# A change to a kernel

A Trainium2 kernel in Tile for eight cores. Each change is traced through the code before it is run; then its result is given, and at the end why.

## The inputs

From the reference program:

~~~python
D_MODEL = 1024
BATCH = 1
SEQ = 1024
DEPTH = 1
N_META = 16
CHUNK = 64
HG_HEADS = 4
HG_DK = 128
HG_DV = 128
GDN_HEADS = 4
GDN_DK = 128
GDN_DV = 128
CONV_W = 4
HG_WIDTH = HG_HEADS * HG_DK
GDN_WIDTH = GDN_HEADS * GDN_DV
D_MIX = HG_WIDTH + GDN_WIDTH
IN_COLS = 4 * HG_WIDTH + 4 * GDN_WIDTH + 2 * GDN_HEADS
EPS = 1e-6
kernel_name = "hymba_hgrn2_gated_deltanet_layer"
_drawn_inputs = setup_float32
def setup_float32(seed: int = 0) -> dict:
    key = jax.random.key(0)
    ks = jax.random.split(key, 14)
    f32 = jnp.float32
    x = jax.random.normal(ks[0], (BATCH, SEQ, D_MODEL), f32)
    meta_tokens = jax.random.normal(ks[1], (N_META, D_MODEL), f32)
    norm_w = 1.0 + 0.02 * jax.random.normal(ks[2], (DEPTH, D_MODEL), f32)
    w_in = jax.random.normal(ks[3], (DEPTH, D_MODEL, IN_COLS), f32) * D_MODEL ** -0.5
    conv_w = jax.random.normal(ks[4], (DEPTH, CONV_W, 3 * GDN_WIDTH), f32) * CONV_W ** -0.5
    hg_lb_logits = 0.5 * jax.random.normal(ks[5], (DEPTH + 1, HG_WIDTH), f32)
    hg_norm_w = 1.0 + 0.02 * jax.random.normal(ks[6], (DEPTH, HG_DV), f32)
    gdn_A_log = jnp.log(jax.random.uniform(ks[7], (DEPTH, GDN_HEADS), f32, 1.0, 16.0))
    dt = jnp.exp(jax.random.uniform(ks[8], (DEPTH, GDN_HEADS), f32, jnp.log(0.001), jnp.log(0.1)))
    gdn_dt_bias = dt + jnp.log(-jnp.expm1(-dt))
    gdn_norm_w = 1.0 + 0.02 * jax.random.normal(ks[9], (DEPTH, GDN_DV), f32)
    w_out = jax.random.normal(ks[10], (DEPTH, D_MIX, D_MODEL), f32) * D_MIX ** -0.5
    final_norm_w = 1.0 + 0.02 * jax.random.normal(ks[11], (D_MODEL,), f32)
    return {"x": x, "meta_tokens": meta_tokens, "norm_w": norm_w, "w_in": w_in, "conv_w": conv_w,
            "hg_lb_logits": hg_lb_logits, "hg_norm_w": hg_norm_w, "gdn_A_log": gdn_A_log,
            "gdn_dt_bias": gdn_dt_bias, "gdn_norm_w": gdn_norm_w, "w_out": w_out,
            "final_norm_w": final_norm_w}
def setup_float32(seed=0):
    import zlib
    import numpy as np
    out = dict(_drawn_inputs(seed))
    spreads = {}
    factors = {'norm_w': 3.43, 'hg_norm_w': 7.387, 'gdn_norm_w': 7.229, 'final_norm_w': 2.829}
    for name, (base, spread) in spreads.items():
        noise = np.random.default_rng([zlib.crc32(name.encode()), seed]).standard_normal(out[name].shape)
        drawn = base * np.exp(spread * noise) if base else spread * noise
        out[name] = __import__('jax').numpy.asarray(drawn.astype(out[name].dtype))
    for name, factor in factors.items():
        out[name] = (out[name] * factor).astype(out[name].dtype)
    return out
def setup_inputs():
    return {k: jnp.asarray(v).astype(jnp.bfloat16) for k, v in setup_float32(0).items()}
~~~

## The kernel

This version passes the check below. Parts that the changes do not touch are left out, as marked.

~~~python
import numpy as np
from concourse import mybir, bass
from concourse.libnrt import PhysicalAddress, get_dma_mask_from_physical, logical_to_physical_core_id
ACT = mybir.ActivationFunctionType
ALU = mybir.AluOpType
BF = mybir.dt.bfloat16
F32 = mybir.dt.float32
U16 = mybir.dt.uint16
NEG = -30000.0
SET_SILU = "silu_and_others"
SET_LNEXP = "natural_log_exp_and_others"
SET_EXP = "exp_and_others"
T = 528
NT = 264
EPS = 1e-6
def input_shard_spec():
    return {}
def _rank_target(arm, rank):
    l = arm.logical
    t = logical_to_physical_core_id(l - l % 8 + rank, arm.node_id_4)
    pa = PhysicalAddress.from_phys(t, node_id=arm.node_id_4)
    return pa.pnc, pa.rid, get_dma_mask_from_physical(arm.pa.phys, t)
# ... lines 23 to 55 left out
def kernel(tc, ins, outs):
    with tc.manual_schedule():
        _kernel(tc, ins, outs)
def _kernel(tc, ins, outs):
    nc = tc.nc
    out = outs[0]
    V, S, G, PE, SP = nc.vector, nc.scalar, nc.gpsimd, nc.tensor, nc.sync
# ... lines 63 to 67 left out
    with ExitStack() as es:
# ... lines 69 to 71 left out
        psM = es.enter_context(tc.psum_pool(name="psM", bufs=4))
        def sb(name, shape, dt=BF):
            return P1.tile(shape, dt, name=name)
        def psb(name):
            return psP.tile([128, 512], F32, name=name, tag="b")
        def ps(name, shape=(128, 512), dt=F32):
            return psM.tile(list(shape), dt, name=name, tag="m")
        cw = cb_np.shape[1]
        CB = sb("CB", [128, cw])
        CF = sb("CF", [128, 24], F32)
        def C(k):
            o, n = off[k]
            return CB[:, o:o + n]
        ident = C("ident")
# ... lines 86 to 98 left out
        S.dma_start(out=CB[:, 0:n0], in_=cb_d[:, 0:n0])
        S.dma_start(out=xp[16:32, :], in_=x[0, 496:512, :])
# ... lines 101 to 107 left out
        wraw = {}
        def load_w(name, base, t=None):
            if t is None:
                t = sb("w_" + name, [128, 8, 128])
            wraw[name] = t
            SP.dma_start(out=t[:, :, 0:128], in_=w_in[0, :, bass.ds(j128 + base, 128)].rearrange("(k p) c -> p k c", p=128))
        def load_x(i):
            SP.dma_start(out=xt[i][:], in_=x[0, bass.ds(half * 512 + 128 * i, 128), :])
# ... lines 116 to 144 left out
        for nm in ("gk", "gq", "gv"):
# ... lines 146 to 152 left out
        AT = sb("AT", [128, 4, 128])
        gout = sb("gout", [128, 7, 1024])
        LV = (1, 2, 4, 8, 16, 32, 64)
# ... lines 156 to 163 left out
        def eps_rsqrt(o, ssq, n, parts):
            t = P2.tile([128, 1], F32, name="rs_t", tag="rs_t")
            S.activation(t[0:parts], ssq, ACT.Ln, scale=1.0 / n, bias=epst[0:parts])
            S.activation(o, t[0:parts], ACT.Exp, scale=-0.5)
        dg = {}
        for nm in ("gk", "gq", "gv"):
            for tap in range(4):
                dg[nm, tap] = sb("dg_%s%d" % (nm, tap), [128, 128])
        def conv_diag(nm, eng):
            g = {"gq": 0, "gk": 1, "gv": 2}[nm]
            for tap in range(4):
                c = 3 * tap + g
                eng.tensor_scalar(dg[nm, tap][:], ident, cvw[:, c:c + 1], 1.0, op0=ALU.mult, op1=ALU.mult)
# ... lines 177 to 182 left out
        RB = sb("RB", [128, T], F32)
# ... lines 184 to 186 left out
        def x_sq(i):
            xx, n = (xp, 32) if i == 0 else (xt[i - 1], 128)
            S.activation(scrA[0:n], xx[:], ACT.Square, accum_out=ssq[0:n, i:i + 1])
        def x_rs(a, b):
            t = P2.tile([128, 5], F32, name="rs_x", tag="rs_x")
            S.activation(t[:, a:b], ssq[:, a:b], ACT.Ln, scale=1.0 / 1024, bias=epst[:])
            S.activation(rs[:, a:b], t[:, a:b], ACT.Exp, scale=-0.5)
        def x_split(a, b):
            V.tensor_copy(rsb[:, 0, a:b], rs[:, a:b])
            V.tensor_tensor(rsb[:, 1, a:b], rs[:, a:b], rsb[:, 0, a:b], op=ALU.subtract)
        def x_rb(h):
            p = rbp[h] = ps("rb%d" % h)
            parts = [(0, 0, 32, selm[:]), (16, 1, 128, ident), (144, 2, 128, ident[:, 0:120])] if h == 0 else \
                [(0, 2, 128, ident[:, 120:128]), (8, 3, 128, ident), (136, 4, 128, ident)]
            for o, c, k, r in parts:
                n = r.shape[-1]
                for i in range(2):
                    PE.matmul(p[:, o:o + n], lhsT=rsb[0:k, i, c:c + 1].to_broadcast([k, 128]), rhs=r, start=(i == 0), stop=(i == 1), skip_group_check=True)
            if h == 0:
                for i in range(2):
                    PE.matmul(p[0:16, 300:301], lhsT=selm[:], rhs=rsb[0:32, i, 0:1], start=(i == 0), stop=(i == 1), skip_group_check=True)
        def x_rbc(h):
            S.copy(RB[:, h * NT:(h + 1) * NT], rbp[h][:, 0:NT])
            if h == 0:
                S.copy(rst[0:16, 4:5], rbp[0][0:16, 300:301])
        def x_tr(i):
            if i < 4:
                pt = ps("pt%d" % i, (128, 8, 128), BF)
                for k in range(8):
                    PE.transpose(pt[:, k, :], xt[i][:, k * 128:(k + 1) * 128], ident)
            else:
                pt = ps("ptp", (128, 8, 16), F32)
                for k in range(8):
                    PE.matmul(pt[:, k, :], lhsT=xp[0:32, k * 128:(k + 1) * 128], rhs=selm[:], start=True, stop=True)
            uts[i] = pt
        def x_ev(i):
            o, n = (16 + 128 * i, 128) if i < 4 else (0, 16)
            V.tensor_tensor(uT[:, :, o:o + n], uts[i][:], nwb[:].unsqueeze(2).to_broadcast([128, 8, n]), op=ALU.mult)
        def proj_half(w, p, h):
            for k in range(8):
                PE.matmul(p, lhsT=w[:, k, 0:128], rhs=uT[:, k, h * NT:(h + 1) * NT], start=(k == 0), stop=(k == 7))
        pjs = {}
        def proj_raw_pe(nm, h):
            pjs[nm, h] = ps("pj_%s%d" % (nm, h), (128, NT))
            proj_half(wraw[nm], pjs[nm, h][:], h)
        def raw_evac(nm, h):
            V.tensor_tensor(raw[nm][:, 3 + h * NT:3 + (h + 1) * NT], pjs[nm, h][:], RB[:, h * NT:(h + 1) * NT], op=ALU.mult)
        def proj_raw(nm, h):
            proj_raw_pe(nm, h)
            raw_evac(nm, h)
        cvT = {nm: sb(nm + "T", [128, T]) for nm in ("gk", "gq", "gv")}
        def conv_half(nm, h):
            pcv = ps("cv_%s%d" % (nm, h), (128, NT))
            for tap in range(4):
                PE.matmul(pcv[:], lhsT=dg[nm, tap][:], rhs=raw[nm][:, h * NT + tap:h * NT + tap + NT], start=(tap == 0), stop=(tap == 3))
            S.activation(cvT[nm][:, h * NT:(h + 1) * NT], pcv[:], ACT.Silu)
        def warm(n):
            pw_ = ps("pwarm")
            for _ in range(n):
                PE.matmul(pw_[:], lhsT=wz[:, 0:128], rhs=wz[:], start=True, stop=True)
        G.memset(ssq[:], 1.0)
        G.memset(gout[:], 0.0)
        def dummy(t, n, w=512):
            for _ in range(n):
                PE.matmul(t[:, 0:w], lhsT=wz[:, 0:128], rhs=wz[:, 0:w], start=True, stop=True)
# ... lines 252 to 314 left out
        SP.dma_start(out=xr[64:128, :], in_=x[0, bass.ds(pid * 64 + 512, 64), :])
        SP.dma_start(out=fnw[:], in_=ins["final_norm_w"][:].unsqueeze(0).to_broadcast([128, 1024]))
        chunks = [(16 + 128 * c, 128) for c in range(4)] + [(0, 16)]
        kT, qT, vgT = cvT["gk"], cvT["gq"], cvT["gv"]
        sqk = sb("sqk", [128, T])
        sqq = sb("sqq", [128, T])
        V.tensor_tensor(sqk[:], kT[:], kT[:], op=ALU.mult)
        V.tensor_tensor(sqq[:], qT[:], qT[:], op=ALU.mult)
        S.preload_act_table_set(SET_LNEXP)
# ... lines 324 to 326 left out
        fE = sb("fE", [128, T], F32)
        pvt = [psb("pv0"), psb("pv1")]
        for c in (4, 0, 1, 2, 3):
            o, n = chunks[c]
            bnk, col = (c // 2, 130 * (c % 2)) if c < 4 else (0, 260)
            for k in range(8):
                PE.matmul(pvt[bnk][0:n, col:col + 130], lhsT=uT[:, k, o:o + n], rhs=wvab[:, k, :], start=(k == 0), stop=(k == 7))
        pst = ps("pst")
        for c, (o, n) in enumerate(chunks):
            PE.matmul(pst[0:n, c:c + 1], lhsT=sqk[:, o:o + n], rhs=C("ones")[:, 0:1], start=True, stop=True)
            PE.matmul(pst[0:n, 5 + c:6 + c], lhsT=sqq[:, o:o + n], rhs=C("ones")[:, 0:1], start=True, stop=True)
        PE.matmul(pst[0:16, 16:32], lhsT=kT[:, 0:16], rhs=kT[:, 0:16], start=True, stop=True)
        aexp = sb("aexp", [128, 4], F32)
        e1 = sb("e1", [128, 2, 5], F32)
# ... lines 341 to 346 left out
        naex = sb("naex", [128, 5], F32)
        V.tensor_scalar(naex[:], aexp[:, bass.ds(jv, 1)].to_broadcast([128, 5]), -1.0, None, op0=ALU.mult)
        V.tensor_scalar(naex[:, 4:5], naex[:, 4:5], m16, None, op0=ALU.mult)
        dtm = sb("dtm", [128, 2, 1], F32)
        V.memset(dtm[:], 0.0)
        V.tensor_copy(dtm[:, 0, :], ald[:, 1, bass.ds(jv, 1)])
        YI = [[psb("Y00"), psb("Y01")], None]
        vh = sb("vh", [128, 5, 128])
        def act1(o, i, fn, **k3):
            def go():
                S.activation(o, i, fn, **k3)
            return go
        hold = {}
        def f_k():
            S.activation(kf[:], fE[:], ACT.Exp, scale=-1.0, bias=lbt[:, 3:4])
            def post():
                V.tensor_scalar(kf[:, 0:16], kf[:, 0:16], m128, None, op0=ALU.mult)
                G.tensor_copy(kh[:], kf[:])
                S.activation(lf[:], kf[:], ACT.Ln, scale=-(1.0 - 1e-7), bias=1.0)
            return [post]
        f_e = act1(fE[:], fE[:], ACT.Exp)
        f_l = act1(fE[:], fE[:], ACT.Ln, bias=1.0)
        def conv_gv(h):
            pcv = ps("cv_gv%d" % h, (128, NT))
            for tap in range(4):
                PE.matmul(pcv[:], lhsT=dg["gv", tap][:], rhs=raw["gv"][:, h * NT + tap:h * NT + tap + NT], start=(tap == 0), stop=(tap == 3))
            hold["cv", h] = pcv
            return None
        def gv_t(h):
            def go():
                o = gvE[:, h * NT:(h + 1) * NT]
                S.activation(o, hold["cv", h][:], ACT.Tanh, scale=0.5)
                return [lambda: V.scalar_tensor_tensor(vgT[:, h * NT:(h + 1) * NT], o, 1.0, hold["cv", h][:], op0=ALU.add, op1=ALU.mult)]
            return go
        def proj_unit(nm, h):
            p = ps("pj_%s%d" % (nm, h), (128, NT))
            proj_half(wraw[nm], p[:], h)
            return p
        for c in range(2):
            PE.matmul(YI[0][0][:, 128 * c:128 * c + 128], lhsT=kT[:, chunks[c][0]:chunks[c][0] + 128], rhs=kT[:, chunks[c][0]:chunks[c][0] + 128], start=True, stop=True)
        pf0 = proj_unit("f", 0)
        pf1 = proj_unit("f", 1)
        pvm = [p[:, 0:260].rearrange("p (c n) -> p c n", n=130) for p in pvt]
        for c in range(5):
            n = chunks[c][1]
            src = pvm[c // 2][:, c % 2, 128:130] if c < 4 else pvt[0][0:16, 388:390]
            V.scalar_tensor_tensor(adt[0:n, :, c:c + 1].rearrange("p a c -> p (a c)"), src, rst[0:n, c:c + 1], dtm[0:n, :, 0], op0=ALU.mult, op1=ALU.add)
        nab = sb("nab", [128, 2, 5], F32)
        V.scalar_tensor_tensor(nab[:], adt[:], -1.0, adt[:], op0=ALU.mult, op1=ALU.min)
        S.activation(e1[:], nab[:], ACT.Exp)
        S.activation(l1[:], e1[:], ACT.Ln, bias=1.0)
        V.tensor_scalar(st[:, 0:4], pst[:, 0:4], EPS, None, op0=ALU.add)
        V.tensor_scalar(st[0:16, 4:5], pst[0:16, 4:5], EPS, None, op0=ALU.add)
        V.tensor_scalar(st[:, 5:9], pst[:, 5:9], EPS, 128.0, op0=ALU.add, op1=ALU.mult)
        V.tensor_scalar(st[0:16, 9:10], pst[0:16, 9:10], EPS, 128.0, op0=ALU.add, op1=ALU.mult)
        S.activation(lnr[:], st[:], ACT.Ln)
        for c in (4, 0, 1, 2, 3):
            if c < 4:
                S.activation(vh[:, c, :], pvm[c // 2][:, c % 2, 0:128], ACT.Copy, scale=rst[:, c:c + 1])
            else:
                S.activation(vh[0:16, 4, :], pvt[0][0:16, 260:388], ACT.Copy, scale=rst[0:16, 4:5])
        gz = sb("gz", [128, 5], F32)
        gzs = sb("gzs", [128, 2, 5])
# ... lines 410 to 419 left out
        V.scalar_tensor_tensor(bst, lnr[:, 0:5], -0.5, lnb, op0=ALU.mult, op1=ALU.add)
        V.tensor_tensor(fE[:, 0:NT], pf0[:], RB[:, 0:NT], op=ALU.mult)
        V.tensor_scalar(fE[:, 0:NT], fE[:, 0:NT], 43.0, None, op0=ALU.min)
        V.tensor_scalar(lbt[:, 3:4], lbt[:, 2:3], -1.0, None, op0=ALU.mult)
        V.tensor_tensor(fE[:, NT:T], pf1[:], RB[:, NT:T], op=ALU.mult)
        for i in range(2):
            PE.matmul(pst[:, 32:37], lhsT=C("tri"), rhs=gzs[:, i, :], start=(i == 0), stop=(i == 1))
        for i in range(2):
            PE.matmul(pst[:, 37:42], lhsT=C("ones"), rhs=gzs[:, i, :], start=(i == 0), stop=(i == 1))
        proj_raw_pe("gv", 0)
        YI[1] = [psb("Y10"), psb("Y11")]
        for c in range(2, 4):
            PE.matmul(YI[1][0][:, 128 * (c - 2):128 * (c - 2) + 128], lhsT=kT[:, chunks[c][0]:chunks[c][0] + 128], rhs=kT[:, chunks[c][0]:chunks[c][0] + 128], start=True, stop=True)
        gam, gl = pst[:, 32:37], pst[:, 37:42]
        spl = sb("spl", [128, 2, 3, 5])
        V.scalar_tensor_tensor(wsk, lnr[:, 0:5], -0.5, gam, op0=ALU.mult, op1=ALU.subtract)
        V.tensor_tensor(bst, bst, gam, op=ALU.add)
# ... lines 437 to 440 left out
        V.tensor_tensor(spl[:, 1, 1:3, :], exin[:, 4:6, :], spl[:, 0, 1:3, :], op=ALU.subtract)
        V.tensor_scalar(fE[:, NT:T], fE[:, NT:T], 43.0, None, op0=ALU.min)
        f_e()
        raw_evac("gv", 0)
        gvE = sb("gvE", [128, T], F32)
        V.tensor_tensor(exin[:, 0, :], gl, wsk, op=ALU.add)
        V.tensor_copy(exin[:, 2, :], gl)
        V.tensor_scalar(lnb, lnb, -0.6931471805599453, None, op0=ALU.add)
        def YB(g, a):
            return {0: (0, 0), 128: (1, 0), 256: (1, 256), 384: (0, 256)}[a]
        def YW(c, a):
            b, o = YB(c // 2, a)
            o += 128 * (c % 2)
            return YI[c // 2][b][:, o:o + 128]
        def YG(g, a):
            b, o = YB(g, a)
            return YI[g][b][:, o:o + 256].rearrange("p (c n) -> p c n", n=128)
        def expo(p, r, q, c, mask, n=128, start=True):
            k2 = dict(skip_group_check=True)
            for i in range(2):
                PE.matmul(p, lhsT=spl[0:n, i, r, c:c + 1].to_broadcast([n, n]), rhs=ident[0:n, 0:n], start=start and i == 0, stop=False, **k2)
            if q is not None:
                expo2(p, q, c, mask, n)
        def expo2(p, q, c, mask, n=128):
            for i in range(2):
                PE.matmul(p, lhsT=ident[0:n, 0:n], rhs=spl[0:n, i, q, c:c + 1].to_broadcast([n, n]), start=False, stop=False, skip_group_check=True)
            PE.matmul(p, lhsT=ident[0:n, 0:n], rhs=C(mask)[0:n, 0:n], start=False, stop=True, skip_group_check=True)
        dec = sb("dec", [128, 5, 128], F32)
        Am = sb("Am", [128, 5, 128])
# ... lines 470 to 476 left out
        S.activation(exo[:], exin[:, 0:4, :], ACT.Exp)
        ckd, ckb, egl, beta = (exo[:, i, :] for i in range(4))
        fk_post = f_k()[0]
        conv_gv(0)
        kw = dict(start=False, stop=True, skip_group_check=True)
        WT = [P1.tile([128, 2, 128], BF, name="WT%d" % g) for g in range(2)]
        XT = [P1.tile([128, 2, 128], BF, name="XT%d" % g) for g in range(2)]
        def blk(t, b, odd):
            return t.rearrange("p c (m h n) -> p c m h n", h=2, n=b)[:, :, :, odd, :]
        def mkb(b, odd, m=2):
            v = C("inv%d" % b).rearrange("p (m h n) -> p m h n", h=2, n=b)[:, :, odd, :]
            return v.unsqueeze(1).to_broadcast([128, m, 64 // b, b])
        for g in range(2):
            a = 2 * g
            V.tensor_tensor(Am[:, a:a + 2, :], YG(g, 0), dec[:, a:a + 2, :], op=ALU.mult)
            V.tensor_tensor(blk(Zt[1][:, a:a + 2, :], 1, 0), blk(Am[:, a:a + 2, :], 1, 0), mkb(1, 0), op=ALU.mult)
            for i in range(2):
                c = a + i
                PE.matmul(YW(c, 128), lhsT=Am[:, c, :], rhs=ident, start=(i == 0), stop=True, skip_group_check=True)
            for i in range(2):
                c = a + i
                PE.matmul(YW(c, 0), lhsT=ident, rhs=Am[:, c, :], start=(i == 0), stop=True, skip_group_check=True)
                PE.matmul(YW(c, 256), lhsT=ident, rhs=ident, **kw)
            S.copy(WT[g][:], YG(g, 128))
            G.tensor_copy(XT[g][:], ident.unsqueeze(1).to_broadcast([128, 2, 128]))
        V.tensor_scalar(exo[:, 1::2, 4:5], exo[:, 1::2, 4:5], m16, None, op0=ALU.mult)
        def inv_evac(g, b):
            a = 2 * g
            if b > 1:
                V.tensor_tensor(blk(Zt[b][:, a:a + 2, :], b, 0), blk(YG(g, 0), b, 0), mkb(b, 0), op=ALU.mult)
                if b < 64:
                    S.copy(WT[g][:], YG(g, 128))
                S.copy(blk(XT[g][:], b // 2, 1), blk(YG(g, 256), b // 2, 1))
        def inv_mm(g, b):
            for i in range(2):
                c = 2 * g + i
                Z = Zt[b][:, c, :]
                if b < 64:
                    ze = Z.rearrange("p (m h n) -> p m h n", h=2, n=b)[:, :, 0, :]
                    oe = YW(c, 0).rearrange("p (m h n) -> p m h n", h=2, n=b)[:, :, 0, :]
                    PE.matmul(oe, lhsT=WT[g][:, i, :], rhs=ze, **kw)
            for i in range(2):
                c = 2 * g + i
                Z = Zt[b][:, c, :]
                if b < 32:
                    PE.matmul(YW(c, 128), lhsT=Z, rhs=WT[g][:, i, :], **kw)
                xo = XT[g][:, i, :].rearrange("p (m h n) -> p m h n", h=2, n=b)[:, :, 1, :]
                oo = YW(c, 256).rearrange("p (m h n) -> p m h n", h=2, n=b)[:, :, 1, :]
                PE.matmul(oo, lhsT=Z, rhs=xo, **kw)
        qg = sb("qg", [128, 4, 128])
        qkd = sb("qkd", [128, 4, 128])
        eq = sb("eq", [128, 4, 128])
        dec2 = sb("dec2", [128, 4, 128], F32)
        def bc(col, n, a, b):
            return col[0:n, a:b].unsqueeze(2).to_broadcast([n, b - a, 128])
        kdB = sb("kdB", [128, 5, 128])
        ukv = sb("ukv", [128, 5, 256])
        idg = sb("idg", [128, 4, 128])
        def f_pqk():
            hold["pqk"] = ps("pqk", (128, 4, 128))
            for c in range(4):
                o = chunks[c][0]
                PE.matmul(hold["pqk"][:, c, :], lhsT=kT[:, o:o + 128], rhs=qT[:, o:o + 128], start=True, stop=True)
        def f_pd2():
            p = hold["pd2"] = ps("pd2", (128, 4, 128))
            for c in range(4):
                expo(p[:, c, :], 2, None, c, None, start=(c == 0))
            return [lambda: S.activation(eq[:], p[:], ACT.Exp)]
        def f_pd2m():
            p = hold["pd2"]
            for c in range(4):
                expo2(p[:, c, :], 1, c, "nincl")
            def post():
                S.activation(dec2[:], p[:], ACT.Exp)
                G.tensor_tensor(qg[:], eq[:], qT[:, 16:T].rearrange("p (c n) -> p c n", n=128), op=ALU.mult)
            def post2():
                V.tensor_tensor(qkd[:], hold["pqk"][:], dec2[:], op=ALU.mult)
            return [post, post2]
        def f_pk():
            p = hold["pk"] = ps("pk", (128, 4, 2, 128), BF)
            for c in range(4):
                o = chunks[c][0]
                PE.transpose(p[:, c, 0, :], kT[:, o:o + 128], ident)
                PE.transpose(p[:, c, 1, :], vgT[:, o:o + 128], ident)
            return [lambda: V.tensor_tensor(ukv[:, 0:4, 0:128], p[:, :, 1, :], bc(beta, 128, 0, 4), op=ALU.mult),
                    lambda: V.tensor_tensor(ukv[:, 0:4, 128:256], p[:, :, 0, :], bc(ckb, 128, 0, 4), op=ALU.mult),
                    lambda: V.tensor_tensor(kdB[:, 0:4, :], p[:, :, 0, :], bc(ckd, 128, 0, 4), op=ALU.mult)]
        uw = sb("uw", [128, 5, 256])
        i16 = ident[0:16, 0:16]
        ZX = {b: sb("ZX%d" % b, [16, 16]) for b in (1, 2, 4, 8)}
        WXs = sb("WXs", [16, 32])
        def px_a():
            p = hold["px"] = pst[0:16, 128:512]
            expo(p[:, 48:64], 1, 0, 4, "nstrict", 16)
            def post():
                S.activation(dec[0:16, 4, 0:16], p[:, 48:64], ACT.Exp)
            def post2():
                V.tensor_tensor(Am[0:16, 4, 0:16], pst[0:16, 16:32], dec[0:16, 4, 0:16], op=ALU.mult)
                V.tensor_tensor(ZX[1][:], Am[0:16, 4, 0:16], C("inv1")[0:16, 0:16], op=ALU.mult)
            return [post, post2]
        def px_b():
            p = hold["px"]
            a = Am[0:16, 4, 0:16]
            PE.matmul(p[:, 16:32], lhsT=a, rhs=i16, start=True, stop=True, skip_group_check=True)
            PE.matmul(p[:, 0:16], lhsT=i16, rhs=a, **kw)
            PE.matmul(p[:, 32:48], lhsT=i16, rhs=i16, **kw)
            return [lambda: V.tensor_copy(WXs[:], p[:, 16:48])]
        def px_level(b):
            def go():
                p = hold["px"]
                if b < 8:
                    PE.matmul(p[:, 0:16], lhsT=WXs[:, 0:16], rhs=ZX[b][:], **kw)
                PE.matmul(p[:, 16:48], lhsT=ZX[b][:], rhs=WXs[:], **kw)
                def post():
                    if b < 8:
                        V.tensor_tensor(ZX[2 * b][:], p[:, 0:16], C("inv%d" % (2 * b))[0:16, 0:16], op=ALU.mult)
                    V.tensor_copy(WXs[:], p[:, 16:48])
                return [post]
            return go
        def px_t():
            pxt = hold["pxt"] = ps("pxt", (16, 2, 128), BF)
            PE.transpose(pxt[:, 0, :], kT[:, 0:16], ident)
            PE.transpose(pxt[:, 1, :], vgT[:, 0:16], ident)
            def post():
                V.tensor_tensor(kdB[0:16, 4:5, :], pxt[:, 0:1, :], bc(ckd, 16, 4, 5), op=ALU.mult)
                V.tensor_tensor(ukv[0:16, 4:5, 0:128], pxt[:, 1:2, :], bc(beta, 16, 4, 5), op=ALU.mult)
            return [post]
        def px_u():
            p = hold["px"]
            PE.matmul(p[:, 128:256], lhsT=WXs[:, 16:32], rhs=ukv[0:16, 4, 0:128], start=True, stop=True)
            return [lambda: V.tensor_copy(uw[0:16, 4, 0:128], p[:, 128:256])]
        Gc = sb("Gc", [128, T], F32)
        Gm = Gc[:, 16:T]
        Eiq = sb("Eiq", [128, 512])
        Qin = sb("Qin", [128, 512])
        Dk = sb("Dk", [128, T], F32)
        Eik = sb("Eik", [128, T])
        Kin = sb("Kin", [128, T])
        KinT = sb("KinT", [128, 5, 128])
        Dl = {b: sb("Dl%d" % b, [128, 512], F32) for b in (64, 32, 16)}
        El = {b: sb("El%d" % b, [128, 512]) for b in (64, 32, 16)}
        X = {b: sb("X%d" % b, [128, 512]) for b in (64, 32, 16)}
        Dd = sb("Dd", [128, 512], F32)
        Edq = sb("Edq", [128, 512])
        Edk = sb("Edk", [128, 512])
        Qd = sb("Qd", [128, 512])
        Kd = sb("Kd", [128, 512])
        cdec = sb("cdec", [128, 4], F32)
        cc = sb("cc", [128, 4], F32)
        def vw(t, b):
            return t.rearrange("p (c n) -> p c n", n=b)
        def hb(t, b):
            return t.rearrange("p (c h n) -> p c h n", h=2, n=b)
        def hg_scan():
            V.tensor_tensor_scan(Gc[:, 0:272], smask[:, 0:272], lf[:, 0:272], 0.0, op0=ALU.mult, op1=ALU.add)
        def hg_scan2():
            V.tensor_tensor_scan(Gc[:, 272:T], smask[:, 272:T], lf[:, 272:T], 0.0, op0=ALU.mult, op1=ALU.add)
            G.tensor_tensor(vw(Dk[:, 16:T], 128), vw(Gm, 128)[:, :, 127:128].to_broadcast([128, 4, 128]), vw(Gm, 128), op=ALU.subtract)
            G.tensor_tensor(Dk[:, 0:16], Gc[:, 15:16].to_broadcast([128, 16]), Gc[:, 0:16], op=ALU.subtract)
        def hg_d():
            for b in (64, 32, 16):
                g4, d4 = hb(Gm, b), hb(Dl[b][:], b)
                ref = g4[:, :, 0, b - 1:b].to_broadcast([128, 512 // (2 * b), b])
                G.tensor_tensor(d4[:, :, 0, :], ref, g4[:, :, 0, :], op=ALU.subtract)
                G.tensor_tensor(d4[:, :, 1, :], g4[:, :, 1, :], ref, op=ALU.subtract)
            G.tensor_tensor(vw(Dd[:], 16), vw(Gm, 16), vw(Gm, 16)[:, :, 7:8].to_broadcast([128, 32, 16]), op=ALU.subtract)
        def hg_dd():
            V.tensor_scalar(Dd[:], Dd[:], 60.0, -60.0, op0=ALU.min, op1=ALU.max)
        def hg_eiq():
            S.activation(Eiq[:], Gm, ACT.Exp)
        def hg_eik():
            S.activation(Eik[:], Dk[:], ACT.Exp)
            return [lambda: G.tensor_tensor(Kin[:], Eik[:], kh[:], op=ALU.mult)]
        def hg_dq():
            S.activation(Edq[:], Dd[:], ACT.Exp)
            return [lambda: G.tensor_tensor(Qd[:], Edq[:], qh[:, 16:T], op=ALU.mult)]
        def hg_dk():
            S.activation(Edk[:], Dd[:], ACT.Exp, scale=-1.0)
            return [lambda: V.tensor_tensor(Kd[:], Edk[:], kh[:, 16:T], op=ALU.mult)]
        def hg_x(b, h, eng):
            x4, e4 = hb(X[b][:], b), hb(El[b][:], b)
            eng.tensor_tensor(x4[:, :, h, :], e4[:, :, h, :], hb((kh if h == 0 else qh)[:, 16:T], b)[:, :, h, :], op=ALU.mult)
        def hg_kt():
            pkt = ps("pkt", (128, 5, 128), BF)
            for c, (o, n) in enumerate(chunks):
                PE.transpose(pkt[0:n, c, :], Kin[:, o:o + n], ident)
            def post():
                S.copy(KinT[:, 0:4, :], pkt[:, 0:4, :])
                S.copy(KinT[0:16, 4, :], pkt[0:16, 4, :])
            return [post]
        def idg_go():
            S.activation(cdec[:], vw(Gm, 128)[:, :, 127:128].rearrange("p c n -> p (c n)"), ACT.Exp)
            for c in range(4):
                V.tensor_scalar(idg[:, c, :], ident, egl[:, c:c + 1], None, op0=ALU.mult)
            G.tensor_copy(cc[:, 1:2], cdec[:, 0:1])
            G.tensor_tensor(cc[:, 2:3], cc[:, 1:2], cdec[:, 1:2], op=ALU.mult)
            G.tensor_tensor(cc[:, 3:4], cc[:, 2:3], cdec[:, 2:3], op=ALU.mult)
        zs = {nm: sb(nm + "_s", [128, T]) for nm in ("zg", "zh", "q")}
        def half_unit(nm, h, part, eng):
            def go():
                if part == 0:
                    hold[nm, h] = (psb("pj_zh%d" % h)[:, 0:NT] if nm == "zh" else ps("pj_%s%d" % (nm, h), (128, NT)))
                p, w = hold[nm, h], wraw[nm]
                for k in range(4 * part, 4 * part + 4):
                    PE.matmul(p[:], lhsT=w[:, k, 0:128], rhs=uT[:, k, h * NT:(h + 1) * NT], start=(k == 0), stop=(k == 7))
                if part == 1:
                    dst = zs[nm][:, h * NT:(h + 1) * NT]
                    def post():
                        V.tensor_tensor(dst, p[:], RB[:, h * NT:(h + 1) * NT], op=ALU.mult)
                    return [post]
            return go
        zE = {"q": fE, "zg": sb("zgE", [128, T], F32), "zh": sb("zhE", [128, T], F32)}
        zsg = {nm: sb(nm + "S", [128, 512]) for nm in ("zg", "zh")}
        def z_t(nm):
            def go():
                a = 0 if nm == "q" else 16
                S.activation(zE[nm][:, a:T], zs[nm][:, a:T], ACT.Tanh, scale=0.5)
                o = qh[:] if nm == "q" else zsg[nm][:]
                return [lambda: V.scalar_tensor_tensor(o, zE[nm][:, a:T], 1.0, zs[nm][:, a:T], op0=ALU.add, op1=ALU.mult)]
            return go
        sched = {}
        def slot(k, fs):
            for f in fs:
                d = 2
                if isinstance(f, tuple):
                    f, d = f
                for i, r in enumerate(f() or ()):
                    sched.setdefault(k + d + i, []).append(r)
        def run_pend(k):
            for r in sched.pop(k, ()):
                r()
        stsend = sb("stsend", [128, 2, 128])
        SHf = sb("SHf", [128, 4, 128], F32)
        SHb = sb("SHb", [128, 4, 128])
        def hu(nm, h, part):
            return half_unit(nm, h, part, V)
        def hg_r():
            hold["pR"] = ps("pR", (128, 4, 128))
            PE.matmul(pst[:, 384:512], lhsT=KinT[0:16, 4, :], rhs=vh[0:16, 4, :], start=True, stop=True)
            for c in range(4):
                PE.matmul(hold["pR"][:, c, :], lhsT=KinT[:, c, :], rhs=vh[:, c, :], start=True, stop=True)
            def post():
                V.tensor_copy(SHf[:, 0, :], pst[:, 384:512])
                G.tensor_copy(SHb[:, 0, :], SHf[:, 0, :])
                hg_s(0)
            return [post]
        def hg_s(c):
            dst = SHf[:, c + 1, :] if c < 3 else stsend[:, 0, :]
            V.scalar_tensor_tensor(dst, SHf[:, c, :], cdec[:, c:c + 1], hold["pR"][:, c, :], op0=ALU.mult, op1=ALU.add)
            if c < 3:
                G.tensor_copy(SHb[:, c + 1, :], SHf[:, c + 1, :])
        def gvh(part):
            def go():
                if part == 0:
                    pjs["gv", 1] = ps("pj_gv1", (128, NT))
                for k in range(4 * part, 4 * part + 4):
                    PE.matmul(pjs["gv", 1][:], lhsT=wraw["gv"][:, k, 0:128], rhs=uT[:, k, NT:T], start=(k == 0), stop=(k == 7))
                if part == 1:
                    return [lambda: raw_evac("gv", 1)]
            return go
        QH = sb("QH", [128, 512])
        def go_load():
            S.preload_act_table_set(SET_EXP)
        def qin_go():
            G.tensor_tensor(Qin[:], Eiq[:], qh[:, 16:T], op=ALU.mult)
            G.tensor_copy(QH[:, 0:128], Qin[:, 0:128])
            for c in (1, 2, 3):
                G.tensor_scalar(QH[:, 128 * c:128 * c + 128], Qin[:, 128 * c:128 * c + 128], cc[:, c:c + 1], 1.0, op0=ALU.mult, op1=ALU.mult)
        def el(b):
            return act1(El[b][:], Dl[b][:], ACT.Exp)
        Q = [
            [fk_post, gvh(0), px_a], [gvh(1)],
            [hu("q", 0, 0), go_load], [hu("q", 0, 1), (gv_t(0), 1), hg_scan],
            [lambda: conv_gv(1), px_b, hg_scan2], [hu("q", 1, 0)],
            [f_pqk, px_level(1), (gv_t(1), 1), hg_eiq], [hu("q", 1, 1), (hg_eik, 1)],
            [f_pd2, px_level(2)], [f_pk, lambda: [hg_d]],
            [f_pd2m, px_level(4), (z_t("q"), 1), lambda: [qin_go]], [idg_go],
            [(hg_kt, 1), px_level(8), el(64)], [hu("zg", 0, 0), px_t, el(32), hg_dd],
        ]
        k_ = 0
        for b in LV:
            for g in range(2):
                inv_evac(g, b)
                inv_mm(g, b)
                run_pend(k_)
                slot(k_, Q[k_])
                k_ += 1
        for g in range(2):
            S.copy(blk(XT[g][:], 64, 1), blk(YG(g, 256), 64, 1))
        PT = sb("PT", [128, 4, 128])
        Qe = sb("Qe", [128, 4, 128])
        PP1 = sb("PP1", [128, 128])
        SG = sb("SG", [128, 4, 128])
        puws = []
        for g in range(2):
            puw = psb("puw%d" % g)[:].rearrange("p (i n) -> p i n", i=2)
            puws.append(puw)
            for i in range(2):
                PE.matmul(puw[:, i, :], lhsT=XT[g][:, i, :], rhs=ukv[:, 2 * g + i, :], start=True, stop=True)
        V.tensor_copy(uw[:, 0:2, 128:256], puws[0][:, :, 128:256])
        S.copy(uw[:, 2:4, 128:256], puws[1][:, :, 128:256])
        for k in sorted(sched):
            run_pend(k)
        px_u_post = px_u()
        px_u_post[0]()
        V.tensor_copy(uw[:, 0:2, 0:128], puws[0][:, :, 0:128])
        S.copy(uw[:, 2:4, 0:128], puws[1][:, :, 0:128])
        el(16)()
        dq = hg_dq()
        dk = hg_dk()
        hg_x(64, 0, G)
        hg_x(64, 1, G)
        dq[0]()
        pwt, pwq = psb("pwt"), psb("pwq")
        def pt_go(a):
            V.tensor_tensor(PT[:, a:a + 2, :], idg[:, a:a + 2, :], pwt[:, 128 * a:128 * a + 256].rearrange("p (i n) -> p i n", n=128), op=ALU.subtract)
        for i in range(4):
            PE.matmul(pwt[:, 128 * i:128 * i + 128], lhsT=uw[:, i, 128:256], rhs=kdB[:, i, :], start=True, stop=True)
            if i == 1:
                PE.matmul(pst[:, 256:384], lhsT=kdB[0:16, 4, :], rhs=uw[0:16, 4, 0:128], start=True, stop=True)
        hg_r_post = hg_r()
        zg_posts = [hu("zg", 0, 1)()[0]]
        V.tensor_copy(SG[:, 0, :], pst[:, 256:384])
        pt_go(0)
        pt_go(2)
        PPs = {1: PP1}
        def qe(a):
            V.tensor_tensor(Qe[:, a:a + 2, :], qg[:, a:a + 2, :], pwq[:, 128 * a:128 * a + 256].rearrange("p (i n) -> p i n", n=128), op=ALU.subtract)
        def qe_pe(a):
            for i in range(2):
                PE.matmul(pwq[:, 128 * (a + i):128 * (a + i) + 128], lhsT=uw[:, a + i, 128:256], rhs=qkd[:, a + i, :], start=True, stop=True)
        for c in range(4):
            pcc = ps("pcc%d" % c, (128, 2, 128))
            PE.matmul(pcc[:, 0, :], lhsT=kdB[:, c, :], rhs=uw[:, c, 0:128], start=True, stop=False)
            PE.matmul(pcc[:, 0, :], lhsT=PT[:, c, :], rhs=SG[:, c, :], start=False, stop=True)
            if c == 0:
                PE.matmul(pcc[:, 1, :], lhsT=kdB[:, 0, :], rhs=uw[:, 0, 128:256], start=True, stop=True)
            if c in (1, 2):
                PE.matmul(pcc[:, 1, :], lhsT=PT[:, c, :], rhs=PPs[c][:], start=True, stop=True)
            if c == 0:
                hu("zg", 1, 0)()
            if c == 1:
                zg_posts.append(hu("zg", 1, 1)()[0])
            if c == 2:
                hu("zh", 0, 0)()
            V.tensor_copy(SG[:, c + 1, :] if c < 3 else stsend[:, 1, :], pcc[:, 0, :])
            if c == 0:
                V.tensor_tensor(PP1[:], idg[:, 0, :], pcc[:, 1, :], op=ALU.subtract)
                hg_r_post[0]()
                zg_posts[0]()
            if c in (1, 2):
                PPs[c + 1] = sb("PP%d" % (c + 1), [128, 128])
                S.copy(PPs[c + 1][:], pcc[:, 1, :])
            if c == 1:
                hg_s(1)
                hg_s(2)
                zg_posts[1]()
                zg_post = z_t("zg")()
            if c == 2:
                hg_s(3)
        stall = sb("stall", [128, 8, 256])
        with tc.collective(replica_groups=group8, shared_outs=[stall[:]], sems=1) as col:
            (recv,) = col.sems
            inc = col.remote_dma_broadcast_einops(stall[:], stsend[:].rearrange("p a b -> p (a b)"), remote_sem=recv, repeat="R p f -> S p R f")
            col.wait_inc(recv, inc, acquire=[stall[:]])
        im1 = sb("im1", [128, 1], F32)
        V.tensor_scalar(im1[:], m128, -1.0, 1.0, op0=ALU.mult, op1=ALU.add)
        qe_pe(0)
        qe_pe(2)
        hu("zh", 0, 1)()[0]()
        hu("zh", 1, 0)()
        hu("zh", 1, 1)()[0]()
        dk[0]()
        qe(0)
        qe(2)
        for b in (32, 16):
            for h in range(2):
                hg_x(b, h, V)
        zh_post = z_t("zh")()
        zg_post[0]()
        QQ = sb("QQ", [128, 4, 128])
        G.tensor_copy(QQ[:, 0, :], Qe[:, 0, :])
        Sin = sb("Sin", [128, 256])
        V.tensor_scalar(Sin[:], stall[:, bass.ds(jv * 2, 1), :].rearrange("p o f -> p (o f)"), im1[:], None, op0=ALU.mult)
        pA = ps("pA", (128, 4, 128))
        for c in range(4):
            o = 128 * c
            PE.matmul(pA[:, c, :], lhsT=Kd[:, o:o + 128], rhs=Qd[:, o:o + 128], start=True, stop=True)
        for c in range(4):
            o = 128 * c
            for b in (16, 32, 64):
                for s0 in range(0, 128, 2 * b):
                    PE.matmul(pA[s0:s0 + b, c, s0 + b:s0 + 2 * b], lhsT=X[b][:, o + s0:o + s0 + b], rhs=X[b][:, o + s0 + b:o + s0 + 2 * b], start=True, stop=True)
        um = C("upper").bitcast(U16).unsqueeze(1).to_broadcast([128, 4, 128])
        V.copy_predicated(AT[:], um, pA[:])
        pqq = ps("pqq", (128, 3, 128))
        for c in (1, 2, 3):
            PE.matmul(pqq[:, c - 1, :], lhsT=PPs[c][:], rhs=Qe[:, c, :], start=True, stop=True)
        S.copy(QQ[:, 1:4, :], pqq[:])
        S.preload_act_table_set(SET_LNEXP)
        zh, zg = zsg["zh"], zsg["zg"]
        pog = ps("pog")
        poh = ps("poh")
        for c in range(4):
            sl = slice(128 * c, 128 * c + 128)
            PE.matmul(pog[:, sl], lhsT=uw[:, c, 0:128], rhs=qkd[:, c, :], start=(c == 0), stop=False, skip_group_check=True)
            PE.matmul(pog[:, sl], lhsT=SG[:, c, :], rhs=Qe[:, c, :], **kw)
        for c in range(4):
            sl = slice(128 * c, 128 * c + 128)
            PE.matmul(poh[:, sl], lhsT=SHb[:, c, :], rhs=Qin[:, sl], start=(c == 0), stop=False, skip_group_check=True)
            PE.matmul(poh[:, sl], lhsT=vh[:, c, :], rhs=AT[:, c, :], **kw)
        zh_post[0]()
        for c in range(4):
            sl = slice(128 * c, 128 * c + 128)
            PE.matmul(poh[:, sl], lhsT=Sin[:, 0:128], rhs=QH[:, sl], **kw)
        for c in range(4):
            sl = slice(128 * c, 128 * c + 128)
            PE.matmul(pog[:, sl], lhsT=Sin[:, 128:256], rhs=QQ[:, c, :], **kw)
        ysend = xt[3][:].rearrange("p (h n) -> p h n", h=2)
        yall = sb("yall", [128, 2, 8, 64])
        pout = [psb("pout0"), psb("pout1")]
        pm = ps("pm", (128, 2, 4))
        sqs, t1s, rrs = [], [], []
        for hh, po in ((0, poh), (1, pog)):
            sqs.append(sb("sq%d" % hh, [128, 512]))
            S.activation(sqs[hh][:], po[:], ACT.Square)
        for hh, po, z in ((0, poh, zh), (1, pog, zg)):
            dummy(pout[0], 2)
            for c in range(4):
# ... lines 906 to 908 left out
            lm = sb("lm%d" % hh, [128, 4], F32)
            S.activation(lm[:], pm[:, hh, :], ACT.Ln, scale=(0.25, 1.0)[hh] / 128, bias=epst[:])
            rrs.append(sb("rr%d" % hh, [128, 4]))
            S.activation(rrs[hh][:], lm[:], ACT.Exp, scale=-0.5)
        for hh in range(2):
            pr = psb("pr%d" % hh)
            dummy(pout[0], 2, 256)
            for c in range(4):
                PE.matmul(pr[:, 128 * c:128 * c + 128], lhsT=rrs[hh][:, c:c + 1].to_broadcast([128, 128]), rhs=ident, start=True, stop=True)
            V.tensor_tensor(ysend[:, hh, :], t1s[hh][:], pr[:], op=ALU.mult)
        with tc.collective(replica_groups=group8, shared_outs=[yall[:, 0], yall[:, 1]], sems=2) as col:
# ... lines 920 to 923 left out
        for n in range(2):
            PE.matmul(pout[n][:], lhsT=ident, rhs=xr[:, n * 512:(n + 1) * 512], start=True, stop=False)
        for hh in range(2):
            for n in range(2):
# ... lines 928 to 935 left out
        for n in range(2):
# ... lines 937 to 939 left out
            if n == 0:
                V.tensor_scalar(rsf[:, 0:1], ssq2[:, 0:1], 1.0 / 1024, EPS, op0=ALU.mult, op1=ALU.add)
        S.activation(rsf[:, 1:2], ssq2[:, 1:2], ACT.Ln, scale=1.0 / 1024, bias=rsf[:, 0:1])
        S.activation(rsf[:, 2:3], rsf[:, 1:2], ACT.Exp, scale=-0.5)
        yo = xt[2]
        NP = 4
        W = 1024 // NP
        for n in range(NP):
            sl = slice(W * n, W * n + W)
            if n % 2 == 0:
                V.tensor_scalar(yo[:, sl], hfn[:, sl], rsf[:, 2:3], None, op0=ALU.mult)
            else:
                S.activation(yo[:, sl], hfn[:, sl], ACT.Copy, scale=rsf[:, 2:3])
        with tc.collective(replica_groups=group8, shared_outs=[gout[:]], sems=NP) as col:
            for arm in tc.SwitchCoreId([mybir.EngineType.Pool], n=512):
# ... lines 955 to 966 left out
        for n in range(NP):
            sl = slice(W * n, W * n + W)
            for h in range(2):
                (SP if h == 0 else S).dma_start(out=out[0, 512 * h + 64:512 * h + 512, sl].rearrange("(r i) d -> i r d", i=64), in_=gout[64 * h:64 * h + 64, :, sl])
~~~

## The check

Each version is built for the chip and then run in the instruction-level simulator with its race detector on. The run must end, and the outputs must be finite and agree with the reference within bounds. A version can fail by a data race, a semaphore race, a deadlock, NaN or inf, wrong values, a read of memory that it has not written, or a refusal by the build. The simulator fills memory that was never written with NaN and refuses most reads of bytes that still belong to an earlier tile. Tile gives a tile its slot at its first write; tiles of one tag take their slots in the order in which the code first writes them, while other ready work may be reordered; a deadlock over slots is found when the kernel is built. The race detector takes semaphore waits and drains, with what follows from them, as order. Queue order serves between TensorE's matmuls and transposes, except in the row-tile case below; on another engine it does not order a compute instruction's write after an earlier compute instruction's read, whatever the distance. It also counts as data races, when nothing orders them, two engines on one PSUM bank and 32-partition quadrant, reads included; two matmuls from different row tiles of one tiling mode into one bank and quadrant; and two Pool instructions in which different Q7 cores both read or both write the same 16 partitions, the cores being counted from each operand's start partition. A wait on an engine's compute instruction covers its earlier compute instructions. Most reads of SBUF or PSUM bytes last written under another tensor's name are refused, padding included.

## Change 1, to the kernel above

~~~diff
--- before.py
+++ after.py
@@ -549,9 +549,9 @@
             def post():
                 S.activation(dec2[:], p[:], ACT.Exp)
                 G.tensor_tensor(qg[:], eq[:], qT[:, 16:T].rearrange("p (c n) -> p c n", n=128), op=ALU.mult)
-            def post2():
-                V.tensor_tensor(qkd[:], hold["pqk"][:], dec2[:], op=ALU.mult)
-            return [post, post2]
+            return [post]
+        def qkd_go():
+            V.tensor_tensor(qkd[:], hold["pqk"][:], dec2[:], op=ALU.mult)
         def f_pk():
             p = hold["pk"] = ps("pk", (128, 4, 2, 128), BF)
             for c in range(4):
@@ -594,12 +594,11 @@
                 return [post]
             return go
         def px_t():
-            pxt = hold["pxt"] = ps("pxt", (16, 2, 128), BF)
-            PE.transpose(pxt[:, 0, :], kT[:, 0:16], ident)
-            PE.transpose(pxt[:, 1, :], vgT[:, 0:16], ident)
+            PE.matmul(pst[0:16, 256:384], lhsT=kT[:, 0:16], rhs=ident, **kw)
+            PE.matmul(pst[0:16, 384:512], lhsT=vgT[:, 0:16], rhs=ident, **kw)
             def post():
-                V.tensor_tensor(kdB[0:16, 4:5, :], pxt[:, 0:1, :], bc(ckd, 16, 4, 5), op=ALU.mult)
-                V.tensor_tensor(ukv[0:16, 4:5, 0:128], pxt[:, 1:2, :], bc(beta, 16, 4, 5), op=ALU.mult)
+                V.tensor_tensor(kdB[0:16, 4, :], pst[0:16, 256:384], ckd[0:16, 4:5].to_broadcast([16, 128]), op=ALU.mult)
+                V.tensor_tensor(ukv[0:16, 4, 0:128], pst[0:16, 384:512], beta[0:16, 4:5].to_broadcast([16, 128]), op=ALU.mult)
             return [post]
         def px_u():
             p = hold["px"]
@@ -666,8 +665,6 @@
             return [post]
         def idg_go():
             S.activation(cdec[:], vw(Gm, 128)[:, :, 127:128].rearrange("p c n -> p (c n)"), ACT.Exp)
-            for c in range(4):
-                V.tensor_scalar(idg[:, c, :], ident, egl[:, c:c + 1], None, op0=ALU.mult)
             G.tensor_copy(cc[:, 1:2], cdec[:, 0:1])
             G.tensor_tensor(cc[:, 2:3], cc[:, 1:2], cdec[:, 1:2], op=ALU.mult)
             G.tensor_tensor(cc[:, 3:4], cc[:, 2:3], cdec[:, 2:3], op=ALU.mult)
@@ -675,7 +672,7 @@
         def half_unit(nm, h, part, eng):
             def go():
                 if part == 0:
-                    hold[nm, h] = (psb("pj_zh%d" % h)[:, 0:NT] if nm == "zh" else ps("pj_%s%d" % (nm, h), (128, NT)))
+                    hold[nm, h] = (psb("pj_%s%d" % (nm, h))[:, 0:NT] if nm == "zh" or (nm == "zg" and h == 1) else ps("pj_%s%d" % (nm, h), (128, NT)))
                 p, w = hold[nm, h], wraw[nm]
                 for k in range(4 * part, 4 * part + 4):
                     PE.matmul(p[:], lhsT=w[:, k, 0:128], rhs=uT[:, k, h * NT:(h + 1) * NT], start=(k == 0), stop=(k == 7))
@@ -744,14 +741,17 @@
                 G.tensor_scalar(QH[:, 128 * c:128 * c + 128], Qin[:, 128 * c:128 * c + 128], cc[:, c:c + 1], 1.0, op0=ALU.mult, op1=ALU.mult)
         def el(b):
             return act1(El[b][:], Dl[b][:], ACT.Exp)
+        def idg2():
+            for c in range(4):
+                S.activation(idg[:, c, :], ident, ACT.Copy, scale=egl[:, c:c + 1])
         Q = [
-            [fk_post, gvh(0), px_a], [gvh(1)],
+            [(px_a, 2), fk_post, gvh(0)], [gvh(1)],
             [hu("q", 0, 0), go_load], [hu("q", 0, 1), (gv_t(0), 1), hg_scan],
-            [lambda: conv_gv(1), px_b, hg_scan2], [hu("q", 1, 0)],
-            [f_pqk, px_level(1), (gv_t(1), 1), hg_eiq], [hu("q", 1, 1), (hg_eik, 1)],
-            [f_pd2, px_level(2)], [f_pk, lambda: [hg_d]],
-            [f_pd2m, px_level(4), (z_t("q"), 1), lambda: [qin_go]], [idg_go],
-            [(hg_kt, 1), px_level(8), el(64)], [hu("zg", 0, 0), px_t, el(32), hg_dd],
+            [(px_b, 1), lambda: conv_gv(1), hg_scan2], [(px_level(1), 1), hu("q", 1, 0)],
+            [hu("q", 1, 1), (gv_t(1), 1), hg_eiq], [(px_level(2), 1), f_pqk, (hg_eik, 1)],
+            [f_pd2], [(px_level(4), 1), f_pk, (z_t("q"), 1), lambda: [hg_d]],
+            [(px_level(8), 1), f_pd2m, (px_t, 2), lambda: [qin_go]], [idg_go],
+            [(hg_kt, 1), idg2], [hu("zg", 0, 0), el(64)],
         ]
         k_ = 0
         for b in LV:
@@ -773,14 +773,16 @@
             puws.append(puw)
             for i in range(2):
                 PE.matmul(puw[:, i, :], lhsT=XT[g][:, i, :], rhs=ukv[:, 2 * g + i, :], start=True, stop=True)
+        px_u_post = px_u()
         V.tensor_copy(uw[:, 0:2, 128:256], puws[0][:, :, 128:256])
         S.copy(uw[:, 2:4, 128:256], puws[1][:, :, 128:256])
-        for k in sorted(sched):
-            run_pend(k)
-        px_u_post = px_u()
+        zg_posts = [hu("zg", 0, 1)()[0]]
         px_u_post[0]()
         V.tensor_copy(uw[:, 0:2, 0:128], puws[0][:, :, 0:128])
         S.copy(uw[:, 2:4, 0:128], puws[1][:, :, 0:128])
+        for k in sorted(sched):
+            run_pend(k)
+        el(32)()
         el(16)()
         dq = hg_dq()
         dk = hg_dk()
@@ -795,9 +797,9 @@
             if i == 1:
                 PE.matmul(pst[:, 256:384], lhsT=kdB[0:16, 4, :], rhs=uw[0:16, 4, 0:128], start=True, stop=True)
         hg_r_post = hg_r()
-        zg_posts = [hu("zg", 0, 1)()[0]]
         V.tensor_copy(SG[:, 0, :], pst[:, 256:384])
         pt_go(0)
+        hg_dd()
         pt_go(2)
         PPs = {1: PP1}
         def qe(a):
@@ -829,11 +831,14 @@
                 S.copy(PPs[c + 1][:], pcc[:, 1, :])
             if c == 1:
                 hg_s(1)
+                hg_x(32, 0, G)
+                hg_x(32, 1, G)
                 hg_s(2)
                 zg_posts[1]()
                 zg_post = z_t("zg")()
             if c == 2:
                 hg_s(3)
+                qkd_go()
         stall = sb("stall", [128, 8, 256])
         with tc.collective(replica_groups=group8, shared_outs=[stall[:]], sems=1) as col:
             (recv,) = col.sems
@@ -841,17 +846,18 @@
             col.wait_inc(recv, inc, acquire=[stall[:]])
         im1 = sb("im1", [128, 1], F32)
         V.tensor_scalar(im1[:], m128, -1.0, 1.0, op0=ALU.mult, op1=ALU.add)
+        dk[0]()
+        hg_x(16, 0, V)
+        hg_x(16, 1, V)
         qe_pe(0)
         qe_pe(2)
-        hu("zh", 0, 1)()[0]()
+        zh0_post = hu("zh", 0, 1)()[0]
         hu("zh", 1, 0)()
-        hu("zh", 1, 1)()[0]()
-        dk[0]()
+        zh1_post = hu("zh", 1, 1)()[0]
+        zh0_post()
         qe(0)
         qe(2)
-        for b in (32, 16):
-            for h in range(2):
-                hg_x(b, h, V)
+        zh1_post()
         zh_post = z_t("zh")()
         zg_post[0]()
         QQ = sb("QQ", [128, 4, 128])
~~~

### Trace

**Step 1. Hunks in order.**
- `f_pd2m`: `post2` is dropped and becomes `qkd_go`, which reads PSUM tile `hold["pqk"]` (tag "m") and `dec2`.
- `px_t`: tile `pxt` goes. Two `**kw` matmuls write `pst[0:16, 256:384]` and `pst[0:16, 384:512]`, and the posts read them.
- `idg_go` loses the `idg` writes; `idg2` does them on ScalarE.
- `half_unit`: "zg", h=1 moves from tag "m" to tag "b".
- `Q`: px stages, `f_pqk`, `z_t`, `el` and `px_t` are moved; `hg_dd` leaves `Q`.
- After the levels: `px_u` and `hu("zg",0,1)` come earlier; `el(32)` comes after the pending posts.
- `hg_dd()` now sits between the two `pt_go`.
- Chain: `hg_x(32,·,G)` at c==1 and `qkd_go()` at c==2.
- After the collective: `dk[0]`, `hg_x(16,·,V)` and the zh posts are reordered.

**Step 2. The `px_t` accumulation.** `kw` has `start=False`. Do columns 256:512 of `pst` hold set bits? The Trainium skill's PSUM page states that a `first_mm` matmul clears the bits of the whole 2 KiB bank in the quadrants it writes. `px_b` issues `PE.matmul(p[:, 16:32], ..., start=True)` on partitions 0-15, so quadrant 0 of the bank is cleared. Later writes there are `p[:, 0:48]`, that is columns 128:176. Columns 256:512 are therefore clear at `px_t` (slot 10), which overwrites. `px_level(8)` is issued before it and nothing accumulates into the px columns after it. `lhsT=kT[:, 0:16], rhs=ident` gives [16,128], the transpose, and the post operands are all [16,128]. Closed by the `start=True` in `px_b`.

**Step 3. Order of the px stages.** `px_a` is in slot 0, d=2: posts at 2 and 3, so `Am` and `ZX[1]` exist before `px_b` at 4. Its post is at 5, and `run_pend(5)` precedes `slot(5)`, where `px_level(1)` runs. Posts: 6, then level 2 at 7 and post at 8; level 4 at 9 and post at 10; level 8 at 10 and post at 11. `px_t` at 10 posts at 12, before `px_u` reads `ukv[0:16, 4]` and overwrites `pst[0:16, 256:384]`. Every reader follows its writer in the code.

**Step 4. Other moved reads in `Q`.** `gv_t(1)` at 6 follows `conv_gv(1)` at 4, and its post at 7 precedes `f_pk` at 9. The q evacuation of h=1 is at 8, `z_t("q")` at 9, `qh` at 10, and `qin_go` at 12 after `cc` at 11. `hg_d` runs at 11, `el(64)` at 13, and `el(32)` and `el(16)` later. `idg2` needs `egl`, written by `exo` long before, and runs at 12 before `pt_go`. `ACT.Copy` with a per-partition `scale` is the form already used for `vh`. These reads are served.

**Step 5. `hg_dd` against `hg_dq`.** `dq = hg_dq()` and `dk = hg_dk()` call `S.activation(Edq[:], Dd[:], ACT.Exp)` and its negative at once. `hg_dd()` now comes later, after `pt_go(0)`. Thus the exponentials read `Dd` unclamped, and the clamp changes bytes nobody reads again. Does this change results? `Edq` and `Edk` are reciprocal, so their product still represents the right decay unless one leaves the range; within 16 positions referenced to position 7 that needs a log decay sum near 88. The lines setting `lbt` are left out (partly left out: _consts), so its reach cannot be counted. A suspicion with a bounded effect, not a certain fault. The in-place write after the ScalarE reads is ordered by the tracked dependence.

**Step 6. Slots of tag "m".** `psM` has `bufs=4`, and `pst = ps("pst")` belongs to it. How many tiles are live, now that `pqk` lives until `qkd_go`?
- Before slot 0: `pst`, `cv_gv0`. Slot 0 adds `pj_gv1`; slot 2 adds `pj_q0`: four.
- Slot 3 frees `pj_gv1`, slot 4 frees `cv_gv0` and adds `cv_gv1`, slot 5 frees `pj_q0` and adds `pj_q1`: `pst`, `cv_gv1`, `pj_q1`.
- Slot 7 frees `cv_gv1` and adds `pqk`. Slot 8 frees `pj_q1` and adds `pd2`. Slot 9 adds `pk`: `pst`, `pqk`, `pd2`, `pk`, four.
- Slot 12 frees `pd2` (`dec2`) and adds `pkt`: four. Slot 13 frees `pk` and `pkt`, then adds `pj_zg0`: `pst`, `pqk`, `pj_zg0`.
- `hg_r()` adds `pR`: four.

Now the chain, c=0: `pcc = ps("pcc0", ...)` is a fifth. The last reads of the four holders are:
- `pst`: `V.tensor_copy(SHf[:, 0, :], pst[:, 384:512])` in `hg_r_post[0]()`;
- `pj_zg0`: `zg_posts[0]()`;
- `pR`: `hg_s(3)` at c==2;
- `pqk`: `qkd_go()` at c==2.

All four stand in the code after `V.tensor_copy(SG[:, c + 1, :] ..., pcc[:, 0, :])` and the `PP1` subtraction of c==0, which read `pcc0`. All are VectorE instructions, and VectorE is a strict FIFO by the Trainium skill's TensorE page. In written order, `pcc0`'s first matmul waits for a slot; the slot waits for a VectorE read; that read stands behind a VectorE copy that waits for `pcc0`. This is a cycle.

**Step 7. Was it so before?** Previously `pqk` was released at slot 13 by `post2`, and `pxt` by its post, both ahead of `pcc0`. The holders were `pst`, `pj_zg0`, `pR`, so `pcc0` was the fourth. `pj_zg1` was the fifth, but VectorE could still read `pcc0`, then `pst`, and so free a slot. The change moved `pj_zg1` to tag "b" and dropped `pxt`, yet neither relieves the moment of `pcc0`.

**Step 8. Can reordering open the cycle?** The copy of `pst[:, 384:512]` and the zg0 evacuation do not depend on `pcc0`. A free scheduler could put them first on VectorE. The kernel runs under `with tc.manual_schedule():`, whose name points to the written order on each engine. The printed lines do not prove how strict it is, and this is the chief doubt.

**Step 9. Remaining places.** Tag "b": `pj_zg1` joins `pwt` and is released by `zg_posts[1]()` at c==1, before `pj_zh0` at c==2; `pwq` and `pj_zh1` follow after `pwt` is free. `psP`'s size is left out. `hg_x(32,·,G)` at c==1 reads `El[32]`, `kh` and `qh`, all written, and only SBUF on Pool. `qkd_go` precedes `qe_pe`. `dk[0]` and `hg_x(16,·,V)` have their inputs. The zh posts precede `z_t("zh")`.

**Step 10. Weighing.** The one fault that follows from a full count is five live tiles over four slots at `pcc0`, with every release behind a reader of `pcc0`. It would be found at build. The late clamp is second and probably harmless in value. The forecast is a deadlock, with a pass possible only if VectorE work is moved ahead.

Verdict before the run: it deadlocks (chance of passing: 30 in 100).

### Result

The version deadlocked.

~~~text
concourse.bass_interp.DeadlockException: Deadlock detected!
Tile pcc0_998 (needed by I-999, InstMatmult from kernel.py::812) is waiting for a slot of tag 'm' of pool 'psM' (bufs=4); all of that tag's slots are held by pR_988, pj_zg0_946, pqk_820, pst_471.
If the tiles on a line above must be live at the same time, raise bufs= for their tag or give some of them another tag.
Core 0, ins I-1000, InstMatmult from kernel.py::813 deadlocked waiting for instruction I-999, InstMatmult from kernel.py::812 to start in instruction I-1000
Core 0, ins I-1001, InstMatmult from kernel.py::815 deadlocked waiting for instruction I-1000, InstMatmult from kernel.py::813 to start in instruction I-1001
Core 0, ins I-1003, InstMatmult from kernel.py::678 deadlocked waiting for instruction I-1001, InstMatmult from kernel.py::815 to start in instruction I-1003
Core 0, ins I-1004, InstMatmult from kernel.py::678 deadlocked waiting for instruction I-1003, InstMatmult from kernel.py::678 to start in instruction I-1004
Core 0, ins I-1005, InstMatmult from kernel.py::678 deadlocked waiting for instruction I-1004, InstMatmult from kernel.py::678 to start in instruction I-1005
Core 0, ins I-1007, InstTensorCopy from kernel.py::824 deadlocked waiting for instruction I-1000, InstMatmult from kernel.py::813 to complete in instruction I-1007
Core 0, ins I-1007, InstTensorCopy from kernel.py::824 deadlocked waiting for instruction I-1001, InstMatmult from kernel.py::815 to complete in instruction I-1007
Core 0, ins I-1008, InstTensorTensor from kernel.py::826 deadlocked waiting for instruction I-1001, InstMatmult from kernel.py::815 to complete in instruction I-1008
Core 0, ins I-1008, InstTensorTensor from kernel.py::826 deadlocked waiting for instruction I-1007, InstTenso
~~~

## Trying a fix

Step 6 found it: `pcc0_998` lacks an 'm' slot, with `pR_988`, `pj_zg0_946`, `pqk_820`, `pst_471` on all four. The extended life of `pqk` set it off. Evacuating `pj_zg0` before the chain keeps `qkd_go` deferred. Step 5's late clamp is mended too.

~~~diff
--- before.py
+++ after.py
@@ -785,4 +785,5 @@
         el(32)()
         el(16)()
+        hg_dd()
         dq = hg_dq()
         dk = hg_dk()
@@ -800,6 +801,6 @@
         V.tensor_copy(SG[:, 0, :], pst[:, 256:384])
         pt_go(0)
-        hg_dd()
         pt_go(2)
+        zg_posts[0]()
         PPs = {1: PP1}
         def qe(a):
@@ -826,5 +827,4 @@
                 V.tensor_tensor(PP1[:], idg[:, 0, :], pcc[:, 1, :], op=ALU.subtract)
                 hg_r_post[0]()
-                zg_posts[0]()
             if c in (1, 2):
                 PPs[c + 1] = sb("PP%d" % (c + 1), [128, 128])
~~~

`pcc0` becomes the fourth tile beside `pst`, `pqk` and `pR`. Its readers then free it and `hg_r_post` frees `pst`, so `pcc1` and `pcc2` find slots, and `pcc3` follows the release of `pcc1`. The moved post waits only for earlier matmuls. The remaining risks are the size of `psP`, which is not printed, with `pj_zg1` on tag "b", and the values of the `start=False` transposes in `px_t`. Both look sound, so a pass is likely. Chance of passing: 85 in 100.

The patched version passed the check.

The run confirms that one release before `pcc0` cures the deadlock; it was not on a chip. `qkd_go` stays deferred, but the zg evacuation can no longer overlap the chain. "Waits only for earlier matmuls" is false: the post also reads `RB` and stands behind `pt_go(2)`. Calling `hg_r_post[0]()` before the loop would free `pst` instead by the same count; that was not run. The `hg_dd` hunk was not tested alone and gives up its late placement.

## Why change 1 failed

A slot passes on only after its tile's last use, so the last use of at least one holder must be able to run without waiting for the new tile. Here the last reads of all four holders were VectorE instructions written behind the c==0 readers of `pcc0`. The refusal names those four holders, and the pass with one of the reads moved ahead bears this out. Before the change, `post2`, run from `sched` ahead of slot 13, was the last reader of `pqk` and freed its slot in time.

On a chip. The build stops while the instructions are being ordered, so no program exists and nothing reaches a chip.

The trace in hindsight. Steps 6 and 7 decided it, and both hold. The result settles step 8's doubt: the releases written behind the c==0 copy did not free a slot in time.

Step 5 raised a second suspicion, the `hg_dd()` written after `hg_dq` and `hg_dk` have read `Dd`. The patched version clamps first again, so its pass does not show whether the late clamp alone would have failed; the decay's reach rests on left-out lines. Step 9 left the size of `psP` open, and the patched version passes with the change's use of tag "b".

To carry over. When a change delays the last use of a tile, list the live tiles of its tag at each first write that now falls within its life. If the slots are full, check that the last use of at least one holder can run without waiting for the new tile. Where the engines keep the written order, as under `tc.manual_schedule()` here: if that use is on an engine that also reads the new tile, it must be written before those reads; on another engine it must not depend on the new tile, directly or through work queued ahead of it.
